# A change to a kernel

A Trainium2 kernel in Tile. Each change is traced through the code before it is run; then its result is given, and at the end why.

## The inputs

From the reference program:

~~~python
D_MODEL = 1024
BATCH = 1
SEQ = 1024
DEPTH = 1
GDN_HEADS = 4
GDN_DK = 128
GDN_DV = 128
GDN_CONV = 4
GDN_CHUNK = 64
MLSTM_HEADS = 4
MLSTM_DK = 128
MLSTM_DV = 128
MLSTM_CHUNK = 64
NSA_HEADS = 8
NSA_GROUPS = 2
NSA_HPG = NSA_HEADS // NSA_GROUPS
NSA_DH = 64
CMP_BLOCK = 32
CMP_STRIDE = 16
SEL_BLOCK = 64
SEL_TOPN = 4
WINDOW = 512
Q_BLOCK = 128
REL_BUCKETS = 32
REL_MAX_DIST = 128
N_BRANCH = 3
BRANCH_W = 512
D_FF = -(-8 * D_MODEL // (3 * 256)) * 256
PLE_DIM = 256
EPS = 1e-6
NEG = -1e30
FORCE_SCORE = 1e4
IN_SIZES = [
    GDN_HEADS * GDN_DK, GDN_HEADS * GDN_DK, GDN_HEADS * GDN_DV, GDN_HEADS * GDN_DV, GDN_HEADS, GDN_HEADS,
    MLSTM_HEADS * MLSTM_DK, MLSTM_HEADS * MLSTM_DK, MLSTM_HEADS * MLSTM_DV, MLSTM_HEADS * MLSTM_DV, MLSTM_HEADS, MLSTM_HEADS,
    NSA_HEADS * NSA_DH] + [NSA_GROUPS * NSA_DH] * 6 + [NSA_HEADS * 3, N_BRANCH * D_MODEL]
D_IN = sum(IN_SIZES)
kernel_name = "hybrid_gdn_mlstm_nsa_block"
~~~

The reference program's inputs, by name, type and shape:

~~~text
x: float32 [1, 1024, 1024]
p: float32 [1, 1, 1024, 256]
rel_bias: float32 [32, 8]
norm_mix: float32 [1, 1024]
w_in: float32 [1, 1024, 8488]
conv_w: float32 [1, 4, 1536]
gdn_a_log: float32 [1, 4]
gdn_dt_bias: float32 [1, 4]
gdn_norm: float32 [1, 128]
mlstm_b_i: float32 [1, 4]
mlstm_b_f: float32 [1, 4]
mlstm_norm: float32 [1, 128]
nsa_q_norm: float32 [1, 64]
nsa_k_norm: float32 [1, 3, 64]
nsa_cmp_pe: float32 [1, 2, 32, 64]
nsa_w_cmp: float32 [1, 2, 32, 64, 64]
w_branch: float32 [1, 3, 512, 1024]
w_out: float32 [1, 1024, 1024]
norm_ffn: float32 [1, 1024]
w_ffn_in: float32 [1, 1024, 5632]
w_ffn_out: float32 [1, 2816, 1024]
norm_ple: float32 [1, 1024]
w_ple_gate: float32 [1, 1024, 1024]
w_ple_proj: float32 [1, 256, 1024]
~~~

## The kernel

This version passes the check below. Parts that the changes do not touch are left out, as marked.

~~~python
import math
from contextlib import ExitStack, contextmanager
import numpy as np
import concourse.bass as bass
import concourse.tile as tile
from concourse import mybir
from concourse._compat import with_exitstack
from concourse.ap import AP
F32 = mybir.dt.float32
F32R = mybir.dt.float32r
I32 = mybir.dt.int32
AF = mybir.ActivationFunctionType
OP = mybir.AluOpType
AX = mybir.AxisListType
P = 128
S = 1024
D = 1024
NT = S // P
KC = D // P
DFF = 2816
NFP = DFF // 256
W_BUFS = 4, 5
NORM_LAG = 6.0
A_BUFS = {"u": 8, "x": 6, "c": 10}
B_BUFS = 10
L_BUFS = 71
ATT_RATE = 3.8
MG_ATT = 10
NORM_AT = [1, 3]
TRX_AT = [0, 0, 1, 1, 3, 3, 4, 4, 7, 8, 9, 10, 11, 12, 13, 14]
FOLLOW_AT = 12
CONST_AT = 2
WARM = 48
COMBINE_LAG = 8.0
CMP_AT = 1, 3
GATES_AHEAD = 4
X_AHEAD = 4
EPS = 1e-6
NEG = -1e30
BIG = 1e9
_CONST_COLS = {}
_SETUP_COLS = {}
def _bucket(dist):
    d = np.maximum(dist, 0)
    df = np.maximum(d, 1).astype(np.float64)
    large = 16 + np.floor(np.log(df / 16) / math.log(8.0) * 16 + 1e-9 * (d > 16)).astype(np.int64)
    large = np.minimum(large, 31)
    return np.where(d < 16, d, large)
def _constants():
    f = np.float32
    cols, early = [], []
    def add(name, a, setup=False):
        a = np.asarray(a, f).reshape(P, -1)
        to, at = (early, _SETUP_COLS) if setup else (cols, _CONST_COLS)
        at[name] = (sum(c.shape[1] for c in to), a.shape[1])
        to.append(a)
    m = np.arange(P)
    add("ident", np.eye(P))
    add("flip", np.eye(P)[::-1], True)
    add("swap", np.roll(np.eye(P), 64, 1))
    same = (m[:, None] // 64) == (m[None] // 64)
    add("blk", same)
    add("tri", same & (m[:, None] <= m[None]), True)
    sel = np.zeros((P, 4, P))
    sel[:64, 0] = 1
    sel[64:, 1] = 1
    sel[63, 2] = 1
    sel[127, 3] = 1
    add("sel", sel, True)
    j = m[:, None] % 64
    i = np.arange(64)[None]
    add("stacki", j == i)
    add("cmask", np.where(i >= j, 0.0, NEG))
    def lev(r, c, s):
        return (r // (2 * s) == c // (2 * s)) & ((r // s) % 2 == 0) & ((c // s) % 2 == 1)
# ... lines 76 to 90 left out
    def onehot(dist, shift):
        b = _bucket(dist)
        o = np.zeros((33, dist.size), f)
        o[b.ravel(), np.arange(dist.size)] += 1.0
        if shift:
            o[31] -= 1.0
        neg = dist.ravel() < 0
        o[:32, neg] = 0.0
        o[32] = np.where(neg, NEG, 0.0)
        return o
    y = np.arange(384)
    near = onehot(255 - y, True)
    b, q = np.meshgrid(np.arange(16), np.arange(128), indexing="ij")
    cmp_ = onehot(992 - (16 * q + b), False)
    return np.concatenate(cols, 1), np.concatenate(early, 1), np.concatenate([near, cmp_], 1)
_C128, _CSET, _C33 = _constants()
def _rows(w):
    return w.reshape(-1, P, w.shape[1]).transpose(1, 0, 2)
_MG = ([0, 1, 2], [3, 4, 5], [6, 7], [8, 9], [10, 11])
def _blocks(w_in, w_branch, w_out, w_ffn_in, w_ffn_out, w_ple_gate, w_ple_proj):
    out = []
    def cols(w, *cs):
        out.append(np.concatenate([_rows(w[:, c:c + n]) for c, n in cs], 2).reshape(P, -1))
    out.append(w_ple_proj.reshape(2, P, 2, 512).transpose(1, 2, 0, 3).reshape(P, -1))
    rows = np.zeros((D, 256), w_in.dtype)
    for dst, src, n in ((0, 2048, 4), (4, 4108, 4), (8, 2052, 4), (12, 4104, 4), (16, 5392, 24)):
        rows[:, dst:dst + n] = w_in[:, src:src + n]
    cols(rows, (0, 256))
    def gates(b):
        cols(w_in, (5416 + 256 * b, 256))
# ... lines 121 to 179 left out
_CH = {"mix": (0, 8), "ffn": (8, 8), "ple": (16, 8), "conv": (24, 48), "gdn": (72, 1), "mls": (73, 1),
       "pe": (74, 64), "rowb": (138, 1)}
def bc(ap, shape):
    return ap.to_broadcast(list(shape))
_HALF = range(0, 4), range(4, 8)
class Trunk:
    def __init__(self, ctx, tc, x, p, w, relb, chan, rowp, wcmp, c128, cset, c33, out, dbg=None):
        self.tc, self.nc, self.ctx = tc, tc.nc, ctx
        self.x, self.p, self.w, self.relb, self.chan_d, self.rowp_d = x, p, w, relb, chan, rowp
        self.wcmp, self.c128_d, self.cset_d, self.c33_d, self.out = wcmp, c128, cset, c33, out
        self.dbg = dbg or {}
        self.sides = []
        self.u2 = {}
        self.pe_time, self.lagging = 0.0, []
        self.flags = set()
        self.nblk, self.keys, self.credit = 0, {}, 0.0
    def mm(self, out, lhsT, rhs, start=True, stop=True):
        self.nc.tensor.matmul(out, lhsT, rhs, start=start, stop=stop)
    def tr(self, out, in_):
        n = in_.shape[0]
        if in_.dtype == F32R:
            self.nc.tensor.transpose(out.bitcast(F32R), in_, self.ident_r[:n, :n])
            return
        self.nc.tensor.transpose(out, in_, self.ident[:n, :n])
    def a4(self, name, dt=F32, tag="c"):
        return self.apool.tile([P, 1032], dt, tag=tag, name=name, bufs=A_BUFS[tag])
    def b2(self, name, dt=F32):
        return self.bpool.tile([P, 512], dt, tag="b", name=name, bufs=B_BUFS)
    def s2(self, name):
        return self.stage.tile([P, 512], F32, tag="s", name=name)
    def l2(self, name, dt=F32, pool=None):
        return (pool or self.late).tile([P, 512], dt, tag="l", name=name)
    def ahead(self, names, depth, load):
        queue, got = list(names), {}
        def get(name):
            while queue and (name not in got or len(got) <= depth):
                n = queue.pop(0)
                got[n] = load(n)
            return got.pop(name)
        return get
    def small(self, name, shape, dt=F32, bufs=None):
        return self.spool.tile(list(shape), dt, tag=name, name=name, **({"bufs": bufs} if bufs else {}))
    def ps(self, name, tag="sd"):
        return self.psum.tile([P, 512], F32, tag=tag, name=name, bufs=self.psbufs[tag])
    def dump(self, name, ap, col=None):
        if name in self.dbg:
            d = self.dbg[name]
            self.nc.sync.dma_start(d if col is None else d[col], ap)
    def rsqrt(self, x, tag, y=None):
        nc = self.nc
        shp = list(x.shape)
        y = y if y is not None else self.small("rsq_y" + tag, shp)
        t = self.small("rsq_t" + tag, shp)
        nc.vector.tensor_scalar(y.bitcast(I32), x.bitcast(I32), -0.5, 1597463007.0, OP.mult, OP.add)
        for _ in range(3):
            nc.vector.tensor_tensor(t, y, y, OP.mult)
            nc.vector.scalar_tensor_tensor(t, t, -0.5, x, OP.mult, OP.mult)
            nc.vector.scalar_tensor_tensor(y, t, 1.5, y, OP.add, OP.mult)
        return y
    def rsqrt_col(self, x, tag):
        nc = self.nc
        y = self.small("rsq_y" + tag, [P, 1], bufs=2)
        t = self.small("rsq_t" + tag, [P, 1], bufs=2)
        nc.vector.tensor_scalar(y.bitcast(I32), x.bitcast(I32), -0.5, 1597463007.0, OP.mult, OP.add)
        c = 1.0
        for _ in range(3):
            nc.vector.scalar_tensor_tensor(t, y, x, y, OP.mult, OP.mult)
            nc.vector.scalar_tensor_tensor(y, t, -3.0 / (c * c), y, OP.add, OP.mult)
            c = -0.5 * c ** 3
        return y, c
    def split(self, hi, lo, src, scale=None):
        nc = self.nc
        if scale is None:
            nc.scalar.activation(hi, src, AF.Copy)
            nc.vector.tensor_tensor(lo, src, hi.bitcast(F32), OP.subtract)
        else:
            nc.scalar.activation(hi, src, AF.Copy, scale=scale)
            nc.vector.scalar_tensor_tensor(lo, src, scale, hi.bitcast(F32), OP.mult, OP.subtract)
    def later(self, lag, fn):
        self.lagging.append((self.pe_time + lag, fn))
    def passed(self, us):
        self.pe_time += us
        while self.lagging and self.lagging[0][0] <= self.pe_time:
            self.lagging.pop(0)[1]()
# ... lines 264 to 283 left out
    def drain_sides(self):
        while self.sides:
            before = len(self.sides)
            moved = False
            for g in list(self.sides):
                try:
                    if next(g) != "wait":
                        moved = True
                except StopIteration:
                    self.sides.remove(g)
                    moved = True
            assert moved, "sides wait for each other"
    @contextmanager
    def in_order(self):
# ... lines 298 to 302 left out
        for i in list(emitted[n:]):
            if i.name in self.loose:
                continue
            if i.engine in last:
                self.tc.add_manual_dep(i, last[i.engine], mybir.DependencyInfo(
                    mybir.DependencyClass.NoSync, mybir.DependencyReason.DATA), reason="in_order")
            last[i.engine] = i.name
    def need(self, *flags):
        while not all(f in self.flags for f in flags):
            yield "wait"
    def run_blocks(self, blocks, rate, both=0, first=None, fetch=None):
# ... lines 314 to 321 left out
        def load(i):
            if i < n:
                self.raw[i] = []
                for q in range(4):
                    t = self.wpool.tile([P, 512], F32, tag="wraw", name="wraw", bufs=W_BUFS[0])
                    dma = nc.sync.dma_start(t, self.w[where[i], :, q * 512:q * 512 + 512])
                    if i == 2 and fetch:
                        self.tc.keep_in_program_order(dma)
                    self.raw[i].append(t)
        def halve(i):
            if i < n:
# ... lines 333 to 336 left out
                for t in parts:
                    hi = self.wpool.tile([P, 512], F32R, tag="whi", name="whi", bufs=W_BUFS[1])
                    lo = self.wpool.tile([P, 512], F32R, tag="wlo", name="wlo", bufs=W_BUFS[1])
# ... lines 340 to 344 left out
        def following(i):
            halve(i + 1)
            load(i + 2)
        def early():
            emitted = nc.cur_bb.bb.instructions
            n = len(emitted)
            last = next(i for i in reversed(emitted) if i.engine == mybir.EngineType.Activation)
            with self.tc.issue_after(last):
                following(0)
            self.loose.update(i.name for i in emitted[n:])
# ... lines 355 to 372 left out
    @staticmethod
    def wcols(wb, kcs, kc, cs):
        o = kc * (2048 // kcs) + cs.start
        return tuple(t[:, o % 512:o % 512 + cs.stop - cs.start] for t in wb[o // 512])
    def chan_block(self, u, evac, ncols=2, kcs=KC, hfs=(0, 1), halves_first=False):
        def gen(wb):
            order = [(ct, hf) for ct in range(ncols) for hf in hfs]
# ... lines 380 to 383 left out
                ps = self.ps("mm", "mm")
# ... lines 385 to 395 left out
        return gen
    def tok_block(self, u, evac, kcs=KC, nsplit=1, tts=range(NT), pair=False):
        def gen(wb):
            n = 2048 // kcs // nsplit
            for tt in tts:
                for s in range(nsplit):
                    ps = self.ps("mm", "mm")
# ... lines 403 to 416 left out
    def to_channels(self, xns, kc, gain):
        hf = len(self.uh) - 1
        ps = self.ps("trx")
        for q in range(4):
            self.tr(ps[:, q * P:q * P + P], xns[q][:, kc * P:kc * P + P])
        t = self.upool.tile([P, 1024], F32R, tag="u", name="u") if hf else self.a4("u", F32R, "u")
        hi, lo = t[:, 0:512], t[:, 512:1024]
        self.split(hi, lo, ps, gain[:, kc:kc + 1])
        self.uh[hf].append((hi, lo))
    def setup(self):
        nc = self.nc
        self.ident = self.cpool.tile([P, P], F32, name="ident")
        ch = self.cpool.tile([P, self.chan_d.shape[1]], F32, name="chan")
        self.chan = {k: ch[:, o:o + n] for k, (o, n) in _CH.items()}
        self.xts = [self.a4("xt")[:, :D] for _ in range(NT)]
        nc.scalar.dma_start(self.ident, self.c128_d[:, :P])
        for tt in range(4):
            self.fetch_x(tt)
        nc.scalar.dma_start(ch, self.chan_d)
    def fetch_x(self, tt):
        self.nc.sync.dma_start(self.xts[tt], self.x[tt * P:tt * P + P])
    def setup2(self):
# ... lines 439 to 445 left out
        c = self.c128 = self.spool.tile([P, self.c128_d.shape[1] - P], F32, name="c128")
# ... lines 447 to 460 left out
    def norm_x(self, i):
        nc = self.nc
        sq = self.small("nr_ssqx", [P, 2], bufs=2)
        for j in range(2):
            nc.scalar.activation(self.junk, self.xts[2 * i + j], AF.Square, scale=D ** -0.5, accum_out=sq[:, j:j + 1])
        nc.vector.tensor_scalar(sq, sq, EPS, None, OP.add)
        r = self.rsqrt(sq, "nr")
        for j in range(2):
            nc.vector.tensor_scalar(self.xts[2 * i + j], self.xts[2 * i + j], r[:, j:j + 1], None, OP.mult)
    def load_constants(self):
        nc = self.nc
        self.rowp = self.b2("rowp")
        nc.sync.dma_start(self.c128, self.c128_d[:, P:])
        nc.sync.dma_start(self.rowp[:, :260], bc(self.rowp_d, [P, 260]))
        nc.sync.dma_start(self.cset, self.cset_d)
    def load_gains(self):
        nc = self.nc
        rp = self.rowp
        coef = self.coef = self.small("coef", [P, 8])
        nc.scalar.activation(coef[:, 0:4], rp[:, 0:4], AF.Exp)
        nc.vector.tensor_scalar(coef[:, 0:4], coef[:, 0:4], -1.0, None, OP.mult)
        nc.vector.memset(coef[:, 4:8], -1.0)
        gk = self.gk = self.small("gk", [P, 3, 64])
        nc.vector.tensor_tensor(gk, rp[:, 68:260].rearrange("p (i d) -> p i d", d=64),
                                bc(rp[:, 4:68].unsqueeze(1), [P, 3, 64]), OP.mult)
        nc.vector.tensor_scalar(gk, gk, 0.125, None, OP.mult)
    def u(self, kc, hf):
        hi, lo = self.uh[hf][kc]
        return hi, lo
    def utok(self, kc, tt):
        hi, lo = self.uh[tt // 4][kc]
        s = slice((tt % 4) * P, (tt % 4) * P + P)
        return hi[:, s], lo[:, s]
# ... lines 494 to 497 left out
        def evac(ct, hf, ps):
            if hf == 0:
                self.tc.keep_in_program_order(
                    nc.vector.tensor_tensor(bias, self.chan["rowb"], self.rowscale, OP.mult))
            nc.scalar.activation(rows[:40, hf * 512:hf * 512 + 512], ps[:40], AF.Identity,
                                 bias=bias[:40], scale=self.rowscale[:40])
            if hf == 1:
                self.flags.add("rows")
# ... lines 506 to 511 left out
        ps = self.ps("gtr")
# ... lines 513 to 538 left out
        ps = self.ps("gcum")
# ... lines 540 to 565 left out
        ps = self.ps("mtr")
# ... lines 567 to 574 left out
        ps = self.ps("mtr2")
# ... lines 576 to 579 left out
        ps = self.ps("msel")
# ... lines 581 to 625 left out
    def row_bcast(self, col, name):
        nc = self.nc
        d = self.b2(name + "_d")
        d3 = d[:, :].rearrange("p (t c) -> p t c", c=64)
        nc.gpsimd.tensor_tensor(d3, bc(self.stacki.unsqueeze(1), [P, NT, 64]),
                                bc(col.unsqueeze(2), [P, NT, 64]), OP.mult)
        ps = self.ps(name)
        self.mm(ps, self.blk, d)
        return ps
    def gdn_blocks(self, h):
        nc = self.nc
        st = self.gd[h] = {}
# ... lines 638 to 655 left out
    def conv_silu(self, xs, tap, name, to=None):
# ... lines 657 to 668 left out
        for hf in range(2):
            for e in range(2):
                nc.vector.scalar_tensor_tensor(to[hf][e], c4(t, hf)[:, :, e], 1.0, c4(y, hf)[:, :, e], OP.add, OP.mult)
    def four_tr(self, src, name, tag="sd"):
        ps = self.ps(name, tag)
        for q in range(4):
            self.tr(ps[:, q * P:q * P + P], src[:, q * P:q * P + P])
        return ps
    def gdn_solve(self, h):
        nc = self.nc
        st = self.gd[h]
        yield from self.need("gdn_gates", ("g", h, "k"))
        H = range(2)
# ... lines 682 to 708 left out
        ps = self.ps("rqs")
# ... lines 710 to 714 left out
        for hf in H:
# ... lines 716 to 728 left out
        for hf in H:
# ... lines 730 to 733 left out
        for hf in H:
# ... lines 735 to 750 left out
        V, W = r3(self.b2("gV")), r3(self.b2("gW"))
        ps = self.ps("lev1")
# ... lines 753 to 755 left out
        for hf in H:
# ... lines 757 to 762 left out
        for e in range(1, 6):
# ... lines 764 to 766 left out
            Q = r3(self.b2("gQ"))
# ... lines 768 to 772 left out
            if e < 5:
# ... lines 774 to 778 left out
                W = W2
            V2 = r3(self.b2("gV"))
            nc.vector.tensor_tensor(V2, V, r3(ps), OP.add)
            V = V2
# ... lines 783 to 787 left out
        for hf in H:
# ... lines 789 to 791 left out
        st.update(V=V, za=za, vt=vt, kd=kd, kq=kq)
        self.flags.add(("gs", h))
    def gdn_scan(self, h):
        nc = self.nc
        st = self.gd[h]
        yield from self.need(("gs", h))
        H = range(2)
# ... lines 799 to 841 left out
        for hf in H:
# ... lines 843 to 846 left out
        for hf in H:
# ... lines 848 to 858 left out
    def mls_blocks(self, h):
        nc = self.nc
        st = self.ml[h] = {}
        def evac(which):
            def f(ct, hf, ps):
                n = which[ct]
                sl = slice(hf * 512, hf * 512 + 512)
                if hf == 0:
                    st[n] = self.a4("m" + n, tag="x")
                if n == "o":
                    nc.scalar.activation(st[n][:, sl], ps, AF.Tanh, scale=0.5)
                else:
                    nc.scalar.activation(st[n][:, sl], ps, AF.Copy, scale=128 ** -0.5 if n == "k" else 1.0)
                if hf == 1:
                    self.flags.add(("m", h, n))
            return f
        return [(self.chan_block(self.u, evac("qk")), None), (self.chan_block(self.u, evac("vo")), None)]
    def mls_side(self, h):
        nc = self.nc
        st = self.ml[h]
        H = range(2)
# ... lines 880 to 886 left out
        E = self.b2("mE")
# ... lines 888 to 891 left out
        ps = self.ps("mqk")
        for c in range(16):
            sl = slice(64 * c, 64 * c + 64)
            self.mm(r3(ps)[64 * (c % 2):64 * (c % 2) + 64, c // 2], st["k"][:, sl], st["q"][:, sl])
        sm = self.b2("mSm")
# ... lines 897 to 899 left out
        for hf in H:
# ... lines 901 to 906 left out
        for hf in H:
            ps = self.four_tr(st["v"][:, hf * 512:hf * 512 + 512], "mvtr")
            nc.scalar.activation(va[:, 4 * hf:4 * hf + 4, 0:128], t4(ps[:, :]), AF.Copy)
            yield
        C = self.small("mC", [P, 129], bufs=2)
        nc.gpsimd.memset(C, 0.0)
        num = self.a4("mnum")[:, :].rearrange("p (t c) -> p t c", c=129)
        for tt in range(NT):
            ops = self.ps("mops")
            for e in range(2):
                c = 2 * tt + e
                pp = slice(64 * e, 64 * e + 64)
                self.mm(ops[pp, 0:129], st["q"][:, 64 * c:64 * c + 64], C)
                self.mm(ops[pp, 129:258], r3(sm)[pp, tt], va[pp, tt])
                if c < 15:
# ... lines 922 to 925 left out
                    C = C2
                yield
            nc.scalar.activation(num[:, tt], ops[:, 0:129], AF.Copy, scale=self.msi[:, tt, h:h + 1])
            nc.vector.tensor_tensor(num[:, tt], num[:, tt], ops[:, 129:258], OP.add)
        den = self.small("m_den", [P, NT])
# ... lines 931 to 947 left out
        for hf in H:
            sl = slice(hf * 512, hf * 512 + 512)
            nc.vector.tensor_tensor(t4(y[:, sl]), num[:, 4 * hf:4 * hf + 4, 0:128], hd(f, hf), OP.mult)
        yield
        yT = self.a4("myT")
        for hf in H:
            sl = slice(hf * 512, hf * 512 + 512)
            ps = self.four_tr(y[:, sl], "mytr")
            nc.vector.scalar_tensor_tensor(yT[:, sl], st["o"][:, sl], 1.0, ps, OP.add, OP.mult)
# ... lines 957 to 961 left out
    def nsa_blocks(self):
        nc = self.nc
        st = self.ns
        st["qss"] = self.small("nqss", [P, NT, 8])
        def q_evac(g):
            def f(tt, s, ps):
                t = self.s2("nq")
                nc.vector.tensor_copy(t[:, :256], ps[:, :256])
                nc.sync.dma_start(self.nq[tt, :, 256 * g:256 * g + 256], t[:, :256])
                sq = t[:, 256:]
                nc.scalar.activation(sq, ps[:, :256], AF.Square)
                nc.vector.tensor_reduce(st["qss"][:, tt, 4 * g:4 * g + 4], sq.rearrange("p (h d) -> p h d", d=64), AX.X, OP.add)
                if tt == 7:
                    self.flags.add(("nq", g))
            return f
        def kv_evac(n, i):
            st["k" + n] = self.a4("nk" + n, tag="x")
            st["v" + n] = self.a4("nv" + n, tag="x")
            st["kss" + n] = self.small("nkss" + n, [P, NT, 2])
            def f(tt, s, ps):
                sl = slice(tt * P, tt * P + P)
                nc.vector.tensor_copy(st["k" + n][:, sl], ps[:, 0:P])
                nc.scalar.activation(st["v" + n][:, sl], ps[:, P:2 * P], AF.Copy)
                sq = self.b2("nksq")[:, :P]
                nc.scalar.activation(sq, ps[:, :P], AF.Square)
                nc.vector.tensor_reduce(st["kss" + n][:, tt], sq.rearrange("p (g d) -> p g d", d=64), AX.X, OP.add)
                if tt == 7:
                    self.flags.add(("nk", n))
            return f
        def c_evac(ct, hf, ps):
            n = "kv"[ct]
            if hf == 0:
                st["c" + n] = self.a4("nc" + n, tag="x")
            nc.scalar.activation(st["c" + n][:, hf * 512:hf * 512 + 512], ps, AF.Copy)
            if hf == 1:
                self.flags.add(("nc", n))
# ... lines 998 to 1000 left out
    def nsa_tables(self):
# ... lines 1002 to 1009 left out
        for i in range(0, n, 512):
# ... lines 1011 to 1014 left out
            self.mm(ps[:8, :w], rb, oh[:33, :w])
            nc.scalar.activation(vecs[i // 1024][:8, i % 1024:i % 1024 + w], ps[:8, :w], AF.Copy)
            yield
        scr = self.dpool.tile([8, n], F32, name="relscr")
# ... lines 1019 to 1033 left out
        for i in range(4):
            ps = self.ps("nearps")
            self.mm(ps, self.flip, fl[i // 2][:, (i % 2) * 512:(i % 2) * 512 + 512])
            t = self.s2("nearst")
            nc.scalar.activation(t, ps, AF.Copy)
            nc.sync.dma_start(self.tabs[:, 512 * i:512 * i + 512], t)
            self.dump("near", t, i)
        yield
        for i in range(2):
            ps = self.ps("nearps")
            self.mm(ps[:, :480], self.flip, fc[:, 480 * i:480 * i + 480])
            t = self.s2("nearst")
            nc.scalar.activation(t[:, :480], ps[:, :480], AF.Copy)
            nc.sync.dma_start(self.tabs[:, 2048 + 480 * i:2528 + 480 * i], t[:, :480])
        yield
    def nsa_load_tables(self):
        nc = self.nc
        nt = [self.a4("near") for _ in range(2)]
        ct = self.a4("cmpb", tag="x")
        for i in range(2):
            nc.sync.dma_start(nt[i][:, :1024], self.tabs[:, 1024 * i:1024 * i + 1024])
        nc.sync.dma_start(ct[:, :960], self.tabs[:, 2048:3008])
        self.near = [nt[i // 2][:, (i % 2) * 512:(i % 2) * 512 + 512] for i in range(4)]
        self.cmpb = [ct[:, 480 * i:480 * i + 480] for i in range(2)]
    def nsa_keys(self, n, i):
        nc = self.nc
        st = self.ns
        yield from self.need(("nk", n))
        ss = st["kss" + n]
        nc.vector.tensor_scalar(ss, ss, 1.0 / 64, EPS, OP.mult, OP.add)
        r = self.rsqrt(ss, "nk")
        k = st["k" + n]
        hht = [self.a4("khh", F32R) for _ in range(2)]
        lot = self.a4("klo", F32R)
        st["hh" + n], st["lo" + n] = hht, lot
        for hf in range(2):
            k4 = k[:, hf * 512:hf * 512 + 512].rearrange("p (t g d) -> p t g d", g=2, d=64)
            nc.vector.tensor_tensor(k4, k4, bc(r[:, 4 * hf:4 * hf + 4].unsqueeze(3), [P, 4, 2, 64]), OP.mult)
            nc.vector.tensor_tensor(k4, k4, bc(self.gk[:, i].unsqueeze(1).unsqueeze(1), [P, 4, 2, 64]), OP.mult)
            yield
            hh = self.a4("khht", F32R)[:, :1024].rearrange("p (t g w d) -> p t g w d", t=4, g=2, w=2)
            lo = self.b2("klot", F32R)
            for w in range(2):
                nc.scalar.activation(hh[:, :, :, w], k4, AF.Copy)
            l4 = lo[:, :].rearrange("p (t g d) -> p t g d", g=2, d=64)
            nc.vector.tensor_tensor(l4, k4, hh[:, :, :, 0].bitcast(F32), OP.subtract)
            yield
            for g in range(3):
                ps = self.ps("khtr")
                for q in range(4):
                    if g < 2:
                        src = hh[:, q, g].rearrange("p w d -> p (w d)")
                    else:
                        src = lo[:, q * P:q * P + P]
                    self.tr(ps[:, q * P:q * P + P], src)
                dst = hht[g] if g < 2 else lot
                nc.scalar.activation(dst[:, hf * 512:hf * 512 + 512], ps, AF.Copy)
                yield
        self.flags.add(("nkT", n))
    def nsa_compress(self):
        nc = self.nc
        st = self.ns
        cv = self.small("cv", [P, 64])
        ckr = self.b2("ckr")[:, :64]
        nc.gpsimd.memset(cv, 0.0)
        nc.gpsimd.memset(ckr, 0.0)
        for i, n in enumerate("kv"):
            wt = [self.a4("wcmp")[:, :1024].rearrange("p (l e) -> p l e", e=64) for _ in range(2)]
            for q in range(2):
                nc.sync.dma_start(wt[q], self.wcmp[i].rearrange("p (l e) -> p l e", e=64)[:, 16 * q:16 * q + 16])
            yield from self.need(("nc", n))
            src = st["c" + n][:, 0:1]
            ov = lambda l0: AP(src.tensor, src.offset + l0, [src.ap[0], [1, 16], [16, 63]])
            pe = self.chan["pe"][:, 32 * i:32 * i + 32]
            kp = []
            for q in range(2):
                t = self.a4("kpe")[:, :1008].rearrange("p (l n) -> p l n", n=63)
                nc.vector.tensor_tensor(t, ov(16 * q), bc(pe[:, 16 * q:16 * q + 16].unsqueeze(2), [P, 16, 63]), OP.add)
                kp.append(t)
            yield
            dst = ckr if n == "k" else cv
            ps = self.ps("ncmp")
            for l in range(32):
                for g in range(2):
                    pp = slice(64 * g, 64 * g + 64)
                    self.mm(ps[64 * g:64 * g + 63, :64], kp[l // 16][pp, l % 16], wt[l // 16][pp, l % 16], l == 0, l == 31)
                if l % 8 == 7:
                    yield
            for g in range(2):
                nc.vector.tensor_copy(dst[64 * g:64 * g + 63], ps[64 * g:64 * g + 63, :64])
            yield
        sq = self.b2("ncsq")[:, :64]
        ss = self.small("ncss", [P, 1])
        nc.vector.tensor_tensor(sq, ckr, ckr, OP.mult)
        nc.vector.tensor_reduce(ss, sq, AX.X, OP.add)
        nc.vector.tensor_scalar(ss, ss, 1.0 / 64, EPS, OP.mult, OP.add)
        r = self.rsqrt(ss, "nc")
        nc.vector.scalar_tensor_tensor(ckr, ckr, r, self.gk[:, 0], OP.mult, OP.mult)
        hh = self.b2("nchh")[:, :2 * P].rearrange("p (g w d) -> p g w d", g=2, w=2)
        lo = self.b2("nclo")[:, :2 * P].rearrange("p (g w d) -> p g w d", g=2, w=2)
        nc.gpsimd.memset(hh, 0.0)
        nc.gpsimd.memset(lo, 0.0)
        for g in range(2):
            gp = slice(64 * g, 64 * g + 64)
            src = bc(ckr[gp].unsqueeze(1), [64, 2, 64])
            nc.vector.tensor_copy(hh[gp, g].bitcast(F32R), src)
            nc.vector.tensor_tensor(lo[gp, g, g].bitcast(F32R), ckr[gp], hh[gp, g, 0], OP.subtract)
        yield
        ps = self.ps("nctr")
        for i in range(4):
            self.tr(ps[:, P * i:P * i + P], (hh, lo)[i // 2][:, i % 2].rearrange("p w d -> p (w d)"))
        ckT = self.small("ckT", [P, 2, 2, P], F32R)
        nc.scalar.activation(ckT, ps[:, :].rearrange("p (i g n) -> p i g n", i=2, g=2), AF.Copy)
        st["ckT"], st["cv"] = ckT, cv
        self.dump("ck", ckr)
        self.dump("cv", cv)
        yield
    def nsa_side(self):
        self.ident_r = self.small("ident_r", [P, P], F32R)
        self.nc.vector.tensor_copy(self.ident_r, self.ident)
        yield from self.nsa_compress()
        yield from self.nsa_keys("s", 1)
        yield from self.nsa_keys("w", 2)
    def nsa_attend(self):
        nc, st = self.nc, self.ns
# ... lines 1159 to 1163 left out
        for qt in range(NT + 1):
# ... lines 1165 to 1184 left out
    def att_query(self, qt):
        nc, st = self.nc, self.ns
# ... lines 1187 to 1191 left out
        for g in range(2):
            hs = slice(4 * g, 4 * g + 4)
            nc.scalar.activation(s[:, hs, g], q[:, hs], AF.Copy)
            nc.vector.tensor_tensor(s[:, hs, 1 - g], q[:, hs], s[:, hs, g].bitcast(F32), OP.subtract)
        out = []
        qT = self.a4("qT", F32R, "x")
        for g in range(2):
            ps = self.ps("qtr", "pt")
            for h in range(4):
                self.tr(ps[:, h * P:h * P + P], s[:, 4 * g + h].rearrange("p w d -> p (w d)"))
            t = qT[:, 512 * g:512 * g + 512]
            nc.scalar.activation(t, ps, AF.Copy)
            out.append(t)
        return out
    def att_scores(self, br, qt, hp):
        nc, st = self.nc, self.ns
        if br == "w" and hp == 0:
            st["qT", qt] = self.att_query(qt)
            st["pc", qt] = self.b2("pc")
            st["o", qt] = self.ps("nso", "o")
            cmp_ = self.att_cmp_scores(qt)
        k0 = max(0, qt - 4) if br == "w" else 0
        nk = (qt + 1 - k0) * P
        nearw = min(nk, 256)
        farw = nk - nearw
        nmx = 3 if farw > 512 else 2
        mx = self.small("n_mx", [P, 4, 3], bufs=3)
        if farw == 0:
            nc.gpsimd.memset(mx, -3e38)
        near = [self.near[2 * g + hp][:, :].rearrange("p (h k) -> p h k", k=256)[:, :, 256 - nearw:] for g in range(2)]
        if br == "s":
            msk = st["msk", qt]
            nb = nearw // 64
            nmt = self.a4("nearm")
            for g in range(2):
                nm = nmt[:, 512 * g:512 * g + 2 * nearw]
                nc.gpsimd.tensor_tensor(
                    nm.rearrange("p (h b c) -> p h b c", h=2, c=64), near[g].rearrange("p h (b c) -> p h b c", c=64),
                    bc(msk[:, g, 2 * qt + 2 - nb:2 * qt + 2].unsqueeze(1).unsqueeze(3), [P, 2, nb, 64]), OP.add)
                near[g] = nm.rearrange("p (h k) -> p h k", h=2)
        lo = st["lo" + br]
        cut = 0 if farw <= 256 else min(farw, 512)
        pts = []
        sm = self.small("n_sum", [P, 2, 2], bufs=3)
        ng = self.small("n_ng", [P, 4], bufs=3)
        gate = self.cg[:, qt].rearrange("p (g h i) -> p g h i", g=2, i=3)[:, :, 2 * hp:2 * hp + 2, 2 if br == "w" else 1]
        for n in range(4):
            g, h = n // 2, 2 * hp + n % 2
            hh = st["hh" + br][g]
            qT = st["qT", qt][g]
            gp = slice(64 * g, 64 * g + 64)
            ql = qT[:, h * P:h * P + P]
            qh = qT[gp, h * P:h * P + P]
            def scores(dst, khh, klo):
                self.mm(dst, ql, khh, True, False)
                self.mm(dst, qh, klo, False, True)
            pt = self.a4("P", tag="u")
            pts.append(pt)
            ks = k0 * P
            if cut:
                sp = self.ps("S", "S")
                scores(sp[:, :cut], hh[:, ks:ks + cut], lo[gp, ks:ks + cut])
            sp2 = self.ps("S", "S")
            scores(sp2[:, :nk - cut], hh[:, ks + cut:ks + nk], lo[gp, ks + cut:ks + nk])
            def far(src, a, b, i):
                if br == "w":
                    bias = self.far[:, 384 - farw:384] if qt < 4 else self.far
                    nc.vector.tensor_tensor_reduce(pt[:, a:b], src, bias, 1.0, -3e38, OP.add, OP.max,
                                                   mx[:, n, i:i + 1])
                else:
                    nb_ = (b - a) // 64
                    nc.vector.tensor_tensor_reduce(
                        pt[:, a:b].rearrange("p (b c) -> p b c", c=64), src.rearrange("p (b c) -> p b c", c=64),
                        bc(msk[:, g, a // 64:b // 64].unsqueeze(2), [P, nb_, 64]), 1.0, -3e38, OP.add, OP.max,
                        mx[:, n, i:i + 1])
            if cut:
                far(sp[:, :cut], 0, cut, 0)
            if farw > cut:
                far(sp2[:, :farw - cut], cut, farw, 2 if cut else 0)
            nc.vector.tensor_tensor_reduce(pt[:, farw:nk], sp2[:, farw - cut:nk - cut], near[g][:, n % 2], 1.0, -3e38,
                                           OP.add, OP.max, mx[:, n, 1:2])
            if n % 2 == 1:
                ns = slice(n - 1, n + 1)
                nc.vector.tensor_reduce(ng[:, ns], mx[:, ns, :nmx], AX.X, OP.max, negate=True)
                for i in (n - 1, n):
                    nc.scalar.activation(pts[i][:, :nk], pts[i][:, :nk], AF.Exp, bias=ng[:, i:i + 1],
                                         accum_out=sm[:, g, i % 2:i % 2 + 1])
                nc.vector.tensor_scalar(sm[:, g], sm[:, g], 1e-30, None, OP.max)
                nc.vector.reciprocal(sm[:, g], sm[:, g])
                nc.vector.tensor_tensor(sm[:, g], sm[:, g], gate[:, g], OP.mult)
                for i in (n - 1, n):
                    nc.vector.tensor_scalar(pts[i][:, :nk], pts[i][:, :nk], sm[:, g, i % 2:i % 2 + 1], None, OP.mult)
            if br == "w" and hp == 0 and n in CMP_AT:
                next(cmp_)
            if n < 3:
                yield None
        if br == "w" and hp == 1:
            self.att_compressed(qt)
        yield {"br": br, "qt": qt, "hp": hp, "k0": k0, "nb": nk // P, "pts": pts}
    def att_cmp_scores(self, qt):
        nc, st = self.nc, self.ns
        ps = self.ps("cst", "pt")
        for g in range(2):
            q = st["qT", qt][g]
            self.mm(ps, st["ckT"][:, 0, g], q, g == 0, False)
            self.mm(ps, st["ckT"][:, 1, g], q, False, g == 1)
        t = self.b2("PT")
        nc.scalar.activation(t, ps, AF.Copy)
        yield
        ps = self.four_tr(t, "cstr", "pt")
# ... lines 1302 to 1309 left out
    def att_compressed(self, qt):
        nc, st = self.nc, self.ns
# ... lines 1312 to 1314 left out
        mx = st["cmx"]
        nc.vector.tensor_tensor(pc3, pc3, b3(mx), OP.subtract)
        nc.scalar.activation(pc, pc, AF.Exp)
        sm = self.small("n_csum", [P, 8], bufs=2)
# ... lines 1319 to 1352 left out
    def att_values(self, t):
        nc, st = self.nc, self.ns
        br, qt, hp, k0, pts = t["br"], t["qt"], t["hp"], t["k0"], t["pts"]
        o = st["o", qt]
        cols = slice(256 * hp, 256 * hp + 256)
        v = st["v" + br]
        nb = t["nb"]
        pend = None
        for kb in range(nb + 1):
            if kb < nb:
                ps = self.ps("ptr", "pt")
                for n in range(4):
                    self.tr(ps[:, n * P:n * P + P], pts[n][:, kb * P:kb * P + P])
                pt = self.b2("PT")
                if kb % 2 == 1:
                    nc.vector.tensor_copy(pt, ps)
                else:
                    nc.scalar.activation(pt, ps, AF.Copy)
            if pend is not None:
                b, pt_ = pend
                for g in range(2):
                    vv = v[:, (k0 + b) * P + 64 * g:(k0 + b) * P + 64 * g + 64]
                    self.mm(o[64 * g:64 * g + 64, cols], vv, pt_[:, 256 * g:256 * g + 256],
                            br == "w" and hp == 0 and b == 0, False)
            pend = (kb, pt) if kb < nb else None
            yield
        if br == "s":
            pc = st["pc", qt]
            ps = self.ps("ctr", "pt")
            for n in range(2):
                h = 2 * hp + n
                self.tr(ps[:, n * P:n * P + P], pc[:, h * P:h * P + P])
            ct = self.b2("PT")
            nc.vector.tensor_copy(ct[:, :256], ps[:, :256])
            for g in range(2):
                gp = slice(64 * g, 64 * g + 64)
                self.mm(o[gp, cols], st["cv"][gp], ct[gp, :256], False, hp == 1)
        if br == "s" and hp == 1:
            yo = self.s2("yo")
            nc.scalar.activation(yo, o, AF.Copy)
            nc.sync.dma_start(self.yc[:, :, qt * P:qt * P + P].rearrange("k p t -> p k t"),
                              yo[:, :].rearrange("p (k t) -> p k t", t=P))
            self.dump("yc", yo, qt)
    def mg_block(self, b, half):
        nc = self.nc
        def evac(ct, hf, ps):
            t = self.s2("mg") if b < MG_ATT or half == 0 else self.l2("mg")
            nc.scalar.activation(t, ps, AF.Tanh, scale=0.5)
            i = 2 * b + ct
            nc.sync.dma_start(self.mg[i, :, hf * 512:hf * 512 + 512], t)
        return (self.chan_block(self.u, evac, hfs=(half,)), ("mg", b))
    def load_y(self, src, scale, first):
        nc = self.nc
        res = {}
        for hf in range(2):
            for kk in range(4):
                t = self.l2("yld")
                dma = nc.sync.dma_start(t, src[kk, :, hf * 512:hf * 512 + 512])
                if first:
                    self.tc.keep_in_program_order(dma)
# ... lines 1413 to 1416 left out
    def branch_blocks(self):
# ... lines 1418 to 1423 left out
        ys = {}
        def load(br):
            ys[br] = self.load_y((self.ya, self.yb, self.yc)[br], nrm[:, br:br + 1] if br < 2 else None, br == 0)
        def load_gate(n):
            t = self.l2("mgld")
            nc.sync.dma_start(t, self.mg[n[0], :, n[1] * 512:n[1] * 512 + 512])
            return t
        gate = self.ahead([(d, hf) for d in range(24) for hf in range(2)], GATES_AHEAD, load_gate)
        def gen_for(br, half):
            def gen(wb):
                if br == 0 and half == 0:
                    self.change_pools()
                if half == 0 and br < 2:
                    load(br + 1)
                y = ys[br]
                def evac(ct, hf, ps):
                    d = 4 * half + ct
                    gt = gate((8 * br + d, hf))
                    if br == 0:
                        a = acc[d, hf] = self.l2("acc")
                        nc.vector.scalar_tensor_tensor(a, gt, 1.0, ps, OP.add, OP.mult)
                    else:
                        t = self.l2("brt")
                        nc.vector.scalar_tensor_tensor(t, gt, 1.0, ps, OP.add, OP.mult)
                        a = acc[d, hf]
                        (nc.vector if br == 2 else nc.gpsimd).tensor_tensor(a, a, t, OP.add)
                    if br == 2:
                        mh, ml = self.l2("mhi", F32R), self.l2("mlo", F32R)
# ... lines 1452 to 1458 left out
        for br in range(3):
# ... lines 1460 to 1465 left out
        def mt(kc, tt):
            hi, lo = self.merged[kc, tt // 4]
            s = slice((tt % 4) * P, (tt % 4) * P + P)
            return hi[:, s], lo[:, s]
        def load_x(n):
            c, tt = n
            t = self.l2("xt")[:, :256]
            nc.sync.dma_start(t, self.x[tt * P:tt * P + P, c * 256:c * 256 + 256])
            return t
        xs = self.ahead([(c, tt) for hf in range(2) for c in range(4) for tt in _HALF[hf]], X_AHEAD, load_x)
        def evac(c):
            def f(tt, s, ps):
                if c == 0:
                    self.h[tt] = [self.l2("h") for _ in range(2)]
                xt = xs((c, tt))
                dst = self.h[tt][c // 2][:, (c % 2) * 256:(c % 2) * 256 + 256]
                nc.vector.tensor_tensor(dst, xt, ps[:, :256], OP.add)
                if c == 3:
                    self.norm_after(tt, "ffn")
            return f
# ... lines 1486 to 1505 left out
        hf, q = tt // 4, tt % 4
# ... lines 1507 to 1518 left out
    def u2c(self, kc, hf):
        return self.u2["ffn", kc, hf]
    def u2t(self, kc, tt):
        hi, lo = self.u2["ple", kc, tt // 4]
        s = slice((tt % 4) * P, (tt % 4) * P + P)
        return hi[:, s], lo[:, s]
    def ffn_combine(self, k):
        nc = self.nc
        B = lambda k, hf: self.u2["ffn", k, hf]
        self.ub["B11"][k], self.ub["B21"][k], self.ub["B22"][k] = B(k, 0), B(k + 4, 0), B(k + 4, 1)
        def part(n, t, pool=None):
            hi, lo = self.l2("ut" + n + "h", F32R, pool), self.l2("ut" + n + "l", F32R, pool)
            nc.scalar.activation(hi, t, AF.Copy)
            nc.gpsimd.tensor_tensor(lo, t, hi.bitcast(F32), OP.subtract)
            self.ub[n][k] = hi, lo
        def whole(pair):
            t = self.l2("uw")
            nc.vector.tensor_tensor(t, pair[0].bitcast(F32), pair[1].bitcast(F32), OP.add)
            return t
# ... lines 1538 to 1552 left out
        def put(f, hf, t):
            hi, lo = self.l2("ahi", F32R), self.l2("alo", F32R)
            nc.scalar.activation(hi, t, AF.Copy)
            nc.gpsimd.tensor_tensor(lo, t, hi.bitcast(F32), OP.subtract)
            act[f, hf] = (hi, lo)
        def gate(ct, hf, ps):
            t = act[ct, hf] = self.l2("sil")
            nc.scalar.activation(t, ps, AF.Silu)
        def up(ct, hf, ps):
            t = act[ct, hf]
            nc.vector.tensor_tensor(t, t, ps, OP.mult)
            put(ct, hf, t)
# ... lines 1565 to 1580 left out
                def product(n, b):
                    ps = self.ps("mm", "mm")
                    w = wb[n]
                    for k in range(4):
                        wh, wl = (t[:, k * P:k * P + P] for t in w)
                        uh, ul = self.ub[b][k]
                        self.mm(ps, wh, uh, k == 0, False)
                        self.mm(ps, wh, ul, False, False)
                        self.mm(ps, wl, uh, False, k == 3)
                    self.passed(2.56)
                    return ps
                def add(x, ps, to=None):
                    t = to if to is not None else self.l2("fc")
                    nc.vector.tensor_tensor(t, x, ps, OP.add)
                    return t
# ... lines 1596 to 1624 left out
                            ps = self.ps("mm", "mm")
# ... lines 1626 to 1650 left out
        def prep(hf):
            for k in range(2):
                ps = self.ps("ptr")
                for q in range(4):
                    o = (q % 2) * 256 + k * P
                    self.tr(ps[:, q * P:q * P + P], self.pts[2 * hf + q // 2][:, o:o + P])
                pT[k, hf] = hi, lo = self.b2("pThi", F32R), self.b2("pTlo", F32R)
                self.split(hi, lo, ps)
# ... lines 1659 to 1668 left out
                    ps = self.ps("mm", "mm")
# ... lines 1670 to 1696 left out
        def load_pp(n):
            c, tt = n
            t = self.l2("sg")
            nc.sync.dma_start(t[:, 256:], self.pp[tt, :, c * 256:c * 256 + 256])
            return t
        pps = self.ahead([(c, tt) for hf in range(2) for c in range(4) for tt in _HALF[hf]], X_AHEAD, load_pp)
        def evac(c):
            def f(tt, s, ps):
                cs = slice((c % 2) * 256, (c % 2) * 256 + 256)
                pg = pps((c, tt))
                t, pp = pg[:, :256], pg[:, 256:]
                nc.scalar.activation(t, ps[:, :256], AF.Sigmoid)
                nc.vector.tensor_tensor(t, t, pp, OP.mult)
                h = self.h[tt][c // 2][:, cs]
                nc.gpsimd.tensor_tensor(t, t, h, OP.add)
                nc.sync.dma_start(self.out[tt * P:tt * P + P, c * 256:c * 256 + 256], t)
            return f
        return [(self.tok_block(self.u2t, evac(c), tts=_HALF[hf]), ("ple", c)) for hf in range(2) for c in range(4)]
    def build(self, stages="ABCNRF"):
        nc, tc = self.nc, self.tc
        self.gd, self.ml, self.ns = {}, {}, {}
        self.cpool = self.ctx.enter_context(tc.tile_pool(name="const", bufs=1))
        self.dpool = self.ctx.enter_context(tc.tile_pool(name="scratch", bufs=1, space=bass.MemoryType.DRAM))
        self.wpool = self.ctx.enter_context(tc.tile_pool(name="weights", bufs=1))
        right = ExitStack()
        self.upool = right.enter_context(tc.tile_pool(name="u1", bufs=KC, side="right"))
        def change():
            right.close()
            self.late2 = self.ctx.enter_context(tc.tile_pool(name="late2", bufs=2 * KC, side="right"))
        self.change_pools = change
        dt = self.dpool
        self.ya = dt.tile([4, P, S], F32, name="ya")
        self.yb = dt.tile([4, P, S], F32, name="yb")
        self.pp = dt.tile([NT, P, D], F32, name="pps")
        self.yc = dt.tile([4, P, S], F32, name="yc")
        self.nq = dt.tile([NT, P, 512], F32, name="nqs")
        self.tabs = dt.tile([P, 3008], F32, name="tabs")
        self.mg = dt.tile([24, P, S], F32, name="mgs")
        MS = bass.MemoryType.PSUM
        with tc.tile_pool(name="small", bufs=1) as self.spool, tc.tile_pool(name="mix", bufs=1) as self.apool, \
                tc.tile_pool(name="halves", bufs=1) as self.bpool, tc.tile_pool(name="stage", bufs=2) as self.stage:
            self.setup()
            with tc.tile_pool(name="ps1", bufs=1, space=MS) as self.psum:
# ... lines 1740 to 1748 left out
                def side():
                    yield from self.gates_side()
                    for h in range(4):
                        yield from self.gdn_solve(h)
                    for h in range(4):
                        yield from self.mls_side(h)
                        if h == 1:
                            yield from self.nsa_tables()
                    yield from self.nsa_side()
                def scans():
                    for h in range(4):
                        yield from self.gdn_scan(h)
# ... lines 1761 to 1763 left out
            with tc.tile_pool(name="ps2", bufs=1, space=MS) as self.psum:
# ... lines 1765 to 1768 left out
        with tc.tile_pool(name="small2", bufs=1) as self.spool, tc.tile_pool(name="late", bufs=L_BUFS) as self.late, \
                tc.tile_pool(name="ps3", bufs=1, space=MS) as self.psum:
# ... lines 1771 to 1774 left out
def tile_trunk(ctx, tc, *args, **kw):
    Trunk(ctx, tc, *args, **kw).build()
def kernel(**inputs):
# ... lines 1778 to 1782 left out
    for k, a in arrays.items():
        args[k[3:-5]] = nc.dram_tensor(k, a.shape, mybir.dt.from_np(a.dtype), kind="ExternalInput").ap()
    args["out"] = nc.dram_tensor("out_0_dram", (S, D), F32, kind="ExternalOutput").ap()
# ... lines 1786 to 1790 left out
~~~

## The check

Each version is built for the chip and then run in the instruction-level simulator with its race detector on. The run must end, and the outputs must be finite and agree with the reference within bounds. A version can fail by a data race, a semaphore race, a deadlock, NaN or inf, wrong values, a read of memory that it has not written, or a refusal by the build. The simulator fills memory that was never written with NaN and refuses most reads of bytes that still belong to an earlier tile. Tile gives a tile its slot at its first write; tiles of one tag take their slots in the order in which the code first writes them, while other ready work may be reordered; a deadlock over slots is found when the kernel is built.

## Change 1, to the kernel above

~~~diff
--- before.py
+++ after.py
@@ -21,8 +21,8 @@
 NFP = DFF // 256
 W_BUFS = 4, 5
 NORM_LAG = 6.0
-A_BUFS = {"u": 8, "x": 6, "c": 10}
-B_BUFS = 10
+A_BUFS = {"u": 8, "x": 6, "c": 12}
+B_BUFS = 8
 L_BUFS = 71
 ATT_RATE = 3.8
 MG_ATT = 10
@@ -1063,32 +1063,26 @@
         nc.vector.tensor_scalar(ss, ss, 1.0 / 64, EPS, OP.mult, OP.add)
         r = self.rsqrt(ss, "nk")
         k = st["k" + n]
-        hht = [self.a4("khh", F32R) for _ in range(2)]
-        lot = self.a4("klo", F32R)
-        st["hh" + n], st["lo" + n] = hht, lot
+        st["hh" + n], st["ll" + n] = ([self.a4("k" + w, F32R) for _ in range(2)] for w in ("hh", "ll"))
         for hf in range(2):
             k4 = k[:, hf * 512:hf * 512 + 512].rearrange("p (t g d) -> p t g d", g=2, d=64)
             nc.vector.tensor_tensor(k4, k4, bc(r[:, 4 * hf:4 * hf + 4].unsqueeze(3), [P, 4, 2, 64]), OP.mult)
             nc.vector.tensor_tensor(k4, k4, bc(self.gk[:, i].unsqueeze(1).unsqueeze(1), [P, 4, 2, 64]), OP.mult)
             yield
-            hh = self.a4("khht", F32R)[:, :1024].rearrange("p (t g w d) -> p t g w d", t=4, g=2, w=2)
-            lo = self.b2("klot", F32R)
+            hl = [self.a4("k" + w, F32R, "x")[:, :1024].rearrange("p (t g w d) -> p t g w d", t=4, g=2, w=2)
+                  for w in ("hht", "llt")]
             for w in range(2):
-                nc.scalar.activation(hh[:, :, :, w], k4, AF.Copy)
-            l4 = lo[:, :].rearrange("p (t g d) -> p t g d", g=2, d=64)
-            nc.vector.tensor_tensor(l4, k4, hh[:, :, :, 0].bitcast(F32), OP.subtract)
+                nc.scalar.activation(hl[0][:, :, :, w], k4, AF.Copy)
+            for w in range(2):
+                nc.vector.tensor_tensor(hl[1][:, :, :, w], k4, hl[0][:, :, :, w].bitcast(F32), OP.subtract)
             yield
-            for g in range(3):
-                ps = self.ps("khtr")
-                for q in range(4):
-                    if g < 2:
-                        src = hh[:, q, g].rearrange("p w d -> p (w d)")
-                    else:
-                        src = lo[:, q * P:q * P + P]
-                    self.tr(ps[:, q * P:q * P + P], src)
-                dst = hht[g] if g < 2 else lot
-                nc.scalar.activation(dst[:, hf * 512:hf * 512 + 512], ps, AF.Copy)
-                yield
+            for i, dst in enumerate((st["hh" + n], st["ll" + n])):
+                for g in range(2):
+                    ps = self.ps("khtr")
+                    for q in range(4):
+                        self.tr(ps[:, q * P:q * P + P], hl[i][:, q, g].rearrange("p w d -> p (w d)"))
+                    nc.scalar.activation(dst[g][:, hf * 512:hf * 512 + 512], ps, AF.Copy)
+                    yield
         self.flags.add(("nkT", n))
     def nsa_compress(self):
         nc = self.nc
@@ -1229,7 +1223,6 @@
                     nm.rearrange("p (h b c) -> p h b c", h=2, c=64), near[g].rearrange("p h (b c) -> p h b c", c=64),
                     bc(msk[:, g, 2 * qt + 2 - nb:2 * qt + 2].unsqueeze(1).unsqueeze(3), [P, 2, nb, 64]), OP.add)
                 near[g] = nm.rearrange("p (h k) -> p h k", h=2)
-        lo = st["lo" + br]
         cut = 0 if farw <= 256 else min(farw, 512)
         pts = []
         sm = self.small("n_sum", [P, 2, 2], bufs=3)
@@ -1237,22 +1230,18 @@
         gate = self.cg[:, qt].rearrange("p (g h i) -> p g h i", g=2, i=3)[:, :, 2 * hp:2 * hp + 2, 2 if br == "w" else 1]
         for n in range(4):
             g, h = n // 2, 2 * hp + n % 2
-            hh = st["hh" + br][g]
-            qT = st["qT", qt][g]
-            gp = slice(64 * g, 64 * g + 64)
-            ql = qT[:, h * P:h * P + P]
-            qh = qT[gp, h * P:h * P + P]
-            def scores(dst, khh, klo):
-                self.mm(dst, ql, khh, True, False)
-                self.mm(dst, qh, klo, False, True)
+            q = st["qT", qt][g][:, h * P:h * P + P]
+            def scores(dst, cs):
+                self.mm(dst, q, st["hh" + br][g][:, cs], True, False)
+                self.mm(dst, q, st["ll" + br][g][:, cs], False, True)
             pt = self.a4("P", tag="u")
             pts.append(pt)
             ks = k0 * P
             if cut:
                 sp = self.ps("S", "S")
-                scores(sp[:, :cut], hh[:, ks:ks + cut], lo[gp, ks:ks + cut])
+                scores(sp[:, :cut], slice(ks, ks + cut))
             sp2 = self.ps("S", "S")
-            scores(sp2[:, :nk - cut], hh[:, ks + cut:ks + nk], lo[gp, ks + cut:ks + nk])
+            scores(sp2[:, :nk - cut], slice(ks + cut, ks + nk))
             def far(src, a, b, i):
                 if br == "w":
                     bias = self.far[:, 384 - farw:384] if qt < 4 else self.far
~~~

### Trace

1. Hunks in order.
- Constants: tag "c" goes from 10 to 12 slots of [P, 1032] fp32, and tag "b" from 10 to 8 slots of [P, 512]. Tag "x" stays at 6 and "u" at 8.
- `nsa_keys`, allocation: two `khh` and one `klo` tile become two `khh` and two `kll`, all in tag "c", under `st["hh"+n]` and `st["ll"+n]`.
- `nsa_keys`, temporaries: `khht` moves from "c" to "x". `klot` in "b" becomes `kllt` in "x", with the low part written twice, once per `w`.
- `nsa_keys`, transposes: three groups per half become four, in PSUM tag "sd", inside `for i, dst in enumerate(...)`.
- `att_scores`: `lo = st["lo" + br]` goes. The second score matmul now contracts over 128 partitions, with `q` against `ll`.

2. Space. Two more "c" slots cost 2 * 1032 * 4 = 8256 bytes per partition. Two fewer "b" slots return 2 * 512 * 4 = 4096. The net growth is 4160 bytes. The small pool and several other tiles are partly left out, so no total can be formed. The change is small beside the 208 KiB that is usable.

3. Does tag "c" hold the new persistent tiles? Branch "s" keeps 2 + 2 and branch "w" keeps 2 + 2, which makes 8. `nsa_load_tables` adds 2 `near` tiles, for 10. `nearm` is transient and has 2 slots left to rotate in. The earlier count was 6 + 2 = 8 of 10, also leaving 2. The two added slots match the two added `kll` tiles, so the printed attention uses close.

4. Does tag "x" hold the temporaries? The projections make `nks`, `nvs`, `nkw`, `nvw`, `nck` and `ncv`, which are 6 tiles. `nsa_side` runs `yield from self.nsa_compress()` first. The last reads of `nck` and `ncv` are the `kpe` additions there, so two slots come free. `khht` and `kllt` then make 4 + 2 = 6. At hf = 1 the new pair waits for the transposes of hf = 0, which were emitted before it. For "w", `nks` is also free. `cmpb` and `qT` use this tag as well. The call of `nsa_load_tables` is left out, and nothing printed puts it in the middle of the keys.

5. Does "b" at 8 slots close? In printed code `att_values` holds the current and pending `PT`, while `pc` and short temporaries are added around them. `nsa_keys` now takes none. Two other places press harder. `gdn_solve` stores `V=V`, a "b" tile, until `gdn_scan`, and rotates `gQ`, `W2` and `gV`. `ple_proj_block` makes `pThi` and `pTlo` for k = 0, 1 and hf = 0, 1, up to 8 tiles, while `rowp` is also a "b" tile. The release points of both are left out, so a slot cycle remains possible but is not shown.

6. New operands. `hl[1][:, :, :, w]` is an F32R SBUF output of VectorE, with inputs `k4` (F32) and `hl[0]` bitcast to F32. Shapes are [P, 4, 2, 64] on all three. Both `w` copies of `hl[0]` are written by ScalarE before both subtractions read them, and Tile orders the two engines by semaphores. `hl[i][:, q, g]` is [P, 2, 64], where `w` and `d` are adjacent, so the flattening to [P, 128] is valid. It is F32R, so `tr` takes `self.ident_r`, written at the top of `nsa_side`.

7. Names and coverage. The outer generator expression is unpacked at once into two lists of two tiles. Both halves of each tile get written: `dst[g][:, hf * 512:hf * 512 + 512]` at hf = 0 covers 0..511 and at hf = 1 covers 512..1023. The largest key column read in `att_scores` is 1023, at qt = 7. No unwritten byte of columns 1024..1031 is read. Each transpose group fills 4 * 128 = 512 columns of one PSUM bank.

8. Score arithmetic. `att_query` puts the high part of q at w = g and the low part at w = 1 - g. Across 128 partitions, q against duplicated high keys gives qh*kh + ql*kh. Against duplicated low keys it gives qh*kl + ql*kl. The former version had only qh*kl in the second matmul, so the added term completes the product. For qt = 7 in branch "w", k0 = 3, nk = 640, farw = 384 and cut = 384. The slices are 384..768 and 768..1024, which are 384 and 256 columns. For branch "s" at qt = 7, nk = 1024 and cut = 512, giving two slices of 512. Each output fits one bank. The flags True/False then False/True write the same columns, so the second matmul accumulates onto the first.

9. The loop variable in `nsa_keys`. The signature is `def nsa_keys(self, n, i)`, and `i` picks the gain row in `bc(self.gk[:, i].unsqueeze(1).unsqueeze(1), [P, 4, 2, 64])`. That line sits inside `for hf in range(2)`. The changed code further down in the same body reads `for i, dst in enumerate((st["hh" + n], st["ll" + n])):`. Does this rebind the parameter? It is a plain `for` in the generator's own scope, so it does. The old loop used `g` and `q` and left `i` alone.

10. By hand for `nsa_keys("s", 1)`: at hf = 0, i = 1 and the gain is row 1. The enumerate loop runs i = 0 and 1 and leaves i = 1. At hf = 1 the gain is again row 1, so branch "s" is unaffected by coincidence.
By hand for `nsa_keys("w", 2)`: at hf = 0, i = 2 and the gain is row 2. The enumerate loop leaves i = 1. At hf = 1, `self.gk[:, 1]` multiplies token tiles 4 to 7. Window keys 512..1023 therefore carry the gain of the selected branch.

11. Does the wrong row matter? `load_gains` builds `gk` from `rp[:, 68:260]`, three separate rows of 64, each times the shared row `rp[:, 4:68]`. The rows are distinct inputs. With differing values, every window score on keys 512 and up changes, for queries in qt = 4 to 7. The softmax changes, then `o`, `yc` and the output. All values stay finite and all bytes written. If the three gains were drawn equal, the error would vanish. The input generator's body does not appear here, so equality cannot be excluded.

12. Weighing. The one fault certain in the code is the rebound `i`: the second half of the window keys uses gain row 1 in place of row 2 on every schedule. It shows as finite wrong output wherever the gains differ beyond the bounds. Next comes a possible slot cycle in tag "b" at 8 slots, which would be met earlier but rests on unprinted lines. Space growth of 4160 bytes is a smaller risk. The forecast is wrong values, with a pass left open mainly for equal gains.

Verdict before the run: it gives wrong values (chance of passing: 23 in 100).

### Result

The version deadlocked.

~~~text
DeadlockException: Deadlock detected!
Tile n_mx_9529 (needed by I-9530, InstMemset from kernel.py::1214) is waiting for a slot of tag 'n_mx' (without tag= or offset=, a tile's tag is its name) of pool 'small' (bufs=3); all of that tag's slots are held by n_mx_9280, n_mx_9343, n_mx_9447.
Tile n_acc_9606 (needed by I-9607, InstMemset from kernel.py::1313) is waiting for a slot of tag 'n_acc' (without tag= or offset=, a tile's tag is its name) of pool 'small' (bufs=1); all of that tag's slots are held by n_acc_9405.
Tile rowp_362 (needed by I-364, InstDMACopy from kernel.py::474) is waiting for a slot of tag 'b' of pool 'halves' (bufs=8); all of that tag's slots are held by pThi_254, pThi_263, pThi_272, pThi_281, pTlo_255, pTlo_264, pTlo_273, pTlo_282.
Tile wraw_575 (needed by I-576, InstDMACopy from kernel.py::327) is waiting for a slot of tag 'wraw' (without tag= or offset=, a tile's tag is its name) of pool 'weights' (bufs=4); all of that tag's slots are held by wraw_192, wraw_194, wraw_196, wraw_198.
Tile mm_443 (needed by I-444, InstMatmult from kernel.py::197) is waiting for a slot of tag 'mm' (without tag= or offset=, a tile's tag is its name) of pool 'ps1' (bufs=2); all of that tag's slots are held by mm_409, mm_434.
If the tiles on a line above must be live at the same time, raise bufs= for their tag or give some of them another tag.
  line 1775, in kernel: with tile.TileContext(nc) as tc:
~~~

## Trying a fix

Step 5 named this pressure: with `B_BUFS = 8`, four `pThi` and four `pTlo` fill tag 'b', so `rowp_362` has no slot. The old 10 is restored, one "c" slot paying for it. Steps 9 and 10 found the rebound `i`, which the deadlock hid; it goes too.

~~~diff
--- before.py
+++ after.py
@@ -22,6 +22,6 @@
 W_BUFS = 4, 5
 NORM_LAG = 6.0
-A_BUFS = {"u": 8, "x": 6, "c": 12}
-B_BUFS = 8
+A_BUFS = {"u": 8, "x": 6, "c": 11}
+B_BUFS = 10
 L_BUFS = 71
 ATT_RATE = 3.8
@@ -1077,9 +1077,9 @@
                 nc.vector.tensor_tensor(hl[1][:, :, :, w], k4, hl[0][:, :, :, w].bitcast(F32), OP.subtract)
             yield
-            for i, dst in enumerate((st["hh" + n], st["ll" + n])):
+            for dst, part in zip((st["hh" + n], st["ll" + n]), hl):
                 for g in range(2):
                     ps = self.ps("khtr")
                     for q in range(4):
-                        self.tr(ps[:, q * P:q * P + P], hl[i][:, q, g].rearrange("p w d -> p (w d)"))
+                        self.tr(ps[:, q * P:q * P + P], part[:, q, g].rearrange("p w d -> p (w d)"))
                     nc.scalar.activation(dst[g][:, hf * 512:hf * 512 + 512], ps, AF.Copy)
                     yield
~~~

Tag "b" gets back the count that passed, and the keys now take none of it. Eleven "c" and ten "b" slots need 65888 bytes, 32 fewer than the failing version. In tag "c", eight key tiles and two `near` leave one slot for `nearm`, whose uses follow one another. A left-out attention tile in "c" that must live beside another is the main risk. `i` stays the gain row in both halves. Chance of passing: 64 in 100.

The patched version passed the check.

The run confirms that ten "b" slots end the deadlock and that eleven "c" slots suffice for this check; it was not run on a chip. That cures the fault. The patch gives up one added "c" slot, leaving one beyond the keys and `near` in attention, and the cut of "b". These runs do not show whether the rebound `i` would have failed the check.

## Why change 1 failed

A tile keeps its slot until its last use, and tiles of one tag are first written in code order. A tag therefore needs a slot for every tile kept alive plus the next one in that order, unless a holder can finish first. Here the eight tiles that `prep` puts in `pT` still have reads to come when `rowp` needs a slot; what holds back their last reads is likely in left-out lines. Before the change, two spare slots protected `load_constants`.

On a chip. The build stops while the instructions are being ordered, so no program exists and nothing reaches a chip.

The trace in hindsight. Step 12 went wrong: it forecast wrong values and put the slot cycle second. Step 5 stopped short: it counted `pThi` and `pTlo` as "up to 8 tiles, while `rowp` is also a "b" tile" and, with the release points left out, rightly called the cycle "possible but is not shown". It never set 8 + 1 = 9 against the new `B_BUFS = 8`. The printed loop of `prep`, which fills `pT` with eight tiles, and `b2("rowp")` were reason enough to rank this risk first, since a build failure comes ahead of any value.

Steps 9 and 10 read the code rightly: `for i, dst in enumerate(...)` rebinds `i`, so the second half of the "w" keys takes `self.gk[:, 1]`. Step 12 ranked that first although step 11 could not say that the gains differ.

Step 2's 8256 - 4096 = 4160 bytes is correct.

To carry over. When a change lowers `bufs` of a shared tag, count for each phase the tiles that still have reads to come, add the next tile of that tag in code order, and compare the sum with the new number. Where the sum is larger, ask whether a holder can finish without the tile that waits. If the lines that decide this are left out, a deadlock stays a leading risk.
